# A change to a kernel

A Trainium2 kernel in Tile. Each change is traced through the code before it is run; then its result is given, and at the end why.

## The reference

~~~python
import jax, jax.numpy as jnp
from jax import lax
import numpy as np
D_MODEL = 1024
BATCH = 1
SEQ = 1024
DEPTH = 2
N_MIXERS = 2
N_A_LAYERS = (DEPTH + 1) // 2
N_B_LAYERS = DEPTH // 2
HGRN_EXPAND = 128
HGRN_HEADS = D_MODEL // HGRN_EXPAND
HGRN_HEAD_K = HGRN_EXPAND
HGRN_HEAD_V = D_MODEL // HGRN_HEADS
HGRN_CHUNK = 32
CONV_WIDTH = 31
D_FF = 4 * D_MODEL
DEEPNORM_ALPHA = (2.0 * DEPTH) ** 0.25
DEEPNORM_BETA = (8.0 * DEPTH) ** -0.25
LN_EPS = 1e-5
RMS_EPS = 1e-6
GATE_EPS = 1e-6
kernel_name = "hgrn2_conformer_interleaved_deepnorm"
def layer_norm(x, g, b):
    x32 = x.astype(jnp.float32)
    mu = jnp.mean(x32, axis=-1, keepdims=True)
    var = jnp.mean(jnp.square(x32 - mu), axis=-1, keepdims=True)
    y = (x32 - mu) * lax.rsqrt(var + LN_EPS) * g.astype(jnp.float32) + b.astype(jnp.float32)
    return y.astype(x.dtype)
def chunkwise_gated_recurrence(q, k, v, b):
    C = q.shape[-2]
    causal = jnp.tril(jnp.ones((C, C), dtype=bool))[:, :, None]
    def step(S, inp):
        qc, kc, vc, bc = inp
        diff = bc[..., :, None, :] - bc[..., None, :, :]
        decay = jnp.where(causal, jnp.exp(jnp.where(causal, diff, 0.0)), 0.0)
        scores = jnp.einsum('bhtd,bhsd,bhtsd->bhts', qc, kc, decay)
        o = (jnp.einsum('bhts,bhsv->bhtv', scores, vc)
             + jnp.einsum('bhtd,bhdv->bhtv', qc * jnp.exp(bc), S))
        b_last = bc[..., -1:, :]
        S = (jnp.exp(b_last)[..., 0, :, None] * S
             + jnp.einsum('bhsd,bhsv->bhdv', kc * jnp.exp(b_last - bc), vc))
        return S, o
    S0 = jnp.zeros(q.shape[1:3] + (q.shape[-1], v.shape[-1]), jnp.float32)
    _, o = lax.scan(step, S0, (q, k, v, b))
    return o
def hgrn2_mixer(h, w_in, lb, norm_g, w_out):
    B_, S_, D = h.shape
    H, dk, dv, C = HGRN_HEADS, HGRN_HEAD_K, HGRN_HEAD_V, HGRN_CHUNK
    nC = S_ // C
    proj = h @ w_in
    q, fz, v, g = jnp.split(proj, 4, axis=-1)
    q = jax.nn.silu(q.astype(jnp.float32))
    lb32 = lb.astype(jnp.float32)
    f = lb32 + (1.0 - lb32) * jax.nn.sigmoid(fz.astype(jnp.float32))
    log_f = jnp.log(jnp.maximum(f, GATE_EPS))
    k = 1.0 - f
    def to_chunks(t, d):
        return t.astype(jnp.float32).reshape(B_, nC, C, H, d).transpose(1, 0, 3, 2, 4)
    qc, kc, vc = to_chunks(q, dk), to_chunks(k, dk), to_chunks(v, dv)
    bc = jnp.cumsum(to_chunks(log_f, dk), axis=-2)
    o = chunkwise_gated_recurrence(qc, kc, vc, bc)
    o = o.transpose(1, 0, 3, 2, 4).reshape(B_, S_, H, dv)
    o = o * lax.rsqrt(jnp.mean(jnp.square(o), axis=-1, keepdims=True) + RMS_EPS)
    o = o * norm_g.astype(jnp.float32).reshape(H, dv)
    o = o.reshape(B_, S_, D) * jax.nn.silu(g.astype(jnp.float32))
    return o.astype(h.dtype) @ w_out
def conformer_conv_mixer(h, w_pw1, b_pw1, w_dw, b_dw, ln_g, ln_b, w_pw2, b_pw2):
    u = h @ w_pw1 + b_pw1
    a, gate = jnp.split(u, 2, axis=-1)
    u = a * jax.nn.sigmoid(gate)
    u = lax.conv_general_dilated(
        u, w_dw[:, None, :].astype(u.dtype), window_strides=(1,), padding=[(CONV_WIDTH - 1, 0)],
        dimension_numbers=('NWC', 'WIO', 'NWC'), feature_group_count=D_MODEL) + b_dw
    u = jax.nn.silu(layer_norm(u, ln_g, ln_b))
    return u @ w_pw2 + b_pw2
def setup_inputs(seed: int = 0) -> dict:
    key = jax.random.key(seed)
    ks = jax.random.split(key, 20)
    D, F, K = D_MODEL, D_FF, CONV_WIDTH
    beta = DEEPNORM_BETA
    def nrm(k, shape, scale):
        return jax.random.normal(k, shape, jnp.float32) * scale
    x = nrm(ks[0], (BATCH, SEQ, D), 1.0)
    ln_mix_g = 1.0 + nrm(ks[1], (DEPTH, D), 0.02)
    ln_mix_b = nrm(ks[2], (DEPTH, D), 0.02)
    ln_ffn_g = 1.0 + nrm(ks[3], (DEPTH, D), 0.02)
    ln_ffn_b = nrm(ks[4], (DEPTH, D), 0.02)
    ffn_w1 = nrm(ks[5], (DEPTH, D, F), D ** -0.5 * beta)
    ffn_w2 = nrm(ks[6], (DEPTH, F, D), F ** -0.5 * beta)
    col_scale = jnp.concatenate([jnp.ones((2 * D,), jnp.float32), jnp.full((D,), beta, jnp.float32),
                                 jnp.ones((D,), jnp.float32)])
    a_w_in = nrm(ks[7], (N_A_LAYERS, D, 4 * D), D ** -0.5) * col_scale
    a_lb_logits = nrm(ks[8], (N_A_LAYERS, D), 0.5)
    a_norm_g = 1.0 + nrm(ks[9], (N_A_LAYERS, D), 0.02)
    a_w_out = nrm(ks[10], (N_A_LAYERS, D, D), D ** -0.5 * beta)
    b_w_pw1 = nrm(ks[11], (N_B_LAYERS, D, 2 * D), D ** -0.5)
    b_b_pw1 = nrm(ks[12], (N_B_LAYERS, 2 * D), 0.02)
    b_w_dw = nrm(ks[13], (N_B_LAYERS, K, D), K ** -0.5)
    b_b_dw = nrm(ks[14], (N_B_LAYERS, D), 0.02)
    b_ln_g = 1.0 + nrm(ks[15], (N_B_LAYERS, D), 0.02)
    b_ln_b = nrm(ks[16], (N_B_LAYERS, D), 0.02)
    b_w_pw2 = nrm(ks[17], (N_B_LAYERS, D, D), D ** -0.5 * beta)
    b_b_pw2 = nrm(ks[18], (N_B_LAYERS, D), 0.02)
    return {"x": x, "ln_mix_g": ln_mix_g, "ln_mix_b": ln_mix_b, "ln_ffn_g": ln_ffn_g, "ln_ffn_b": ln_ffn_b,
            "ffn_w1": ffn_w1, "ffn_w2": ffn_w2,
            "a_w_in": a_w_in, "a_lb_logits": a_lb_logits, "a_norm_g": a_norm_g, "a_w_out": a_w_out,
            "b_w_pw1": b_w_pw1, "b_b_pw1": b_b_pw1, "b_w_dw": b_w_dw, "b_b_dw": b_b_dw,
            "b_ln_g": b_ln_g, "b_ln_b": b_ln_b, "b_w_pw2": b_w_pw2, "b_b_pw2": b_b_pw2}
def reference(x, ln_mix_g, ln_mix_b, ln_ffn_g, ln_ffn_b, ffn_w1, ffn_w2,
              a_w_in, a_lb_logits, a_norm_g, a_w_out,
              b_w_pw1, b_b_pw1, b_w_dw, b_b_dw, b_ln_g, b_ln_b, b_w_pw2, b_b_pw2):
    lb_soft = jax.nn.softmax(a_lb_logits.astype(jnp.float32), axis=0)
    lb_all = jnp.cumsum(lb_soft, axis=0) - lb_soft[0]
    for i in range(DEPTH):
        j = i // N_MIXERS
        if i % N_MIXERS == 0:
            mix = hgrn2_mixer(x, a_w_in[j], lb_all[j], a_norm_g[j], a_w_out[j])
        else:
            mix = conformer_conv_mixer(x, b_w_pw1[j], b_b_pw1[j], b_w_dw[j], b_b_dw[j],
                                       b_ln_g[j], b_ln_b[j], b_w_pw2[j], b_b_pw2[j])
        x = layer_norm(DEEPNORM_ALPHA * x + mix, ln_mix_g[i], ln_mix_b[i])
        ff = jnp.square(jax.nn.relu(x @ ffn_w1[i])) @ ffn_w2[i]
        x = layer_norm(DEEPNORM_ALPHA * x + ff, ln_ffn_g[i], ln_ffn_b[i])
    return x
_drawn_inputs = setup_inputs
def setup_inputs(seed=0):
    import zlib
    import numpy as np
    out = dict(_drawn_inputs(seed))
    spreads = {}
    factors = {'a_norm_g': 8.0,
     'b_b_pw1': 8.0,
     'b_b_dw': 7.133,
     'b_ln_g': 8.0,
     'b_ln_b': 8.0,
     'b_b_pw2': 4.16}
    for name, (base, spread) in spreads.items():
        noise = np.random.default_rng([zlib.crc32(name.encode()), seed]).standard_normal(out[name].shape)
        drawn = base * np.exp(spread * noise) if base else spread * noise
        out[name] = __import__('jax').numpy.asarray(drawn.astype(out[name].dtype))
    for name, factor in factors.items():
        out[name] = (out[name] * factor).astype(out[name].dtype)
    return out
~~~

## The kernel

This version passes the check below. Parts that the changes do not touch are left out, as marked.

~~~python
from contextlib import ExitStack
from math import prod
import concourse.bass as bass
import concourse.tile as tile
from concourse import mybir
from concourse.masks import make_identity
F32 = mybir.dt.float32
F32R = mybir.dt.float32r
I32 = mybir.dt.int32
AF = mybir.ActivationFunctionType
ALU = mybir.AluOpType
PSUM = bass.MemoryType.PSUM
P = 128
# ... lines 14 to 16 left out
H = 8
HT = 512
NTB = HT // P
TAPS = 31
PAD = TAPS - 1
NFC = 8
ALPHA = 4.0 ** 0.25
LN_EPS = 1e-5
RMS_EPS = 1e-6
GATE_EPS = 1e-6
QSCALE = 2.0**-30
# ... lines 28 to 34 stand in the diff
class Ring:
    def __init__(self, views):
        self.views, self.at = list(views), 0
    def __call__(self):
        self.at += 1
        return self.views[(self.at - 1) % len(self.views)]
class Slots:
    def __init__(self, nc, vector, slots, raws=None, spare=None, rate=0, when=()):
        self.nc, self.vector, self.slots, self.raws = nc, vector, slots, raws
        self.queue, self.todo, self.behind = [], [], []
        self.spare, self.rate, self.when, self.made = spare, rate, when, 0
    def plan(self, aps):
        self.todo.extend(aps)
    def split(self, slot, raw, c=slice(None)):
        self.nc.scalar.copy(out=slot[:, 0, c], in_=raw[:, c])
        self.vector.tensor_tensor(out=slot[:, 1, c], in0=raw[:, c], in1=slot[:, 0, c].bitcast(F32), op=ALU.subtract)
    def load(self, pieces=1):
        src, slot = self.todo.pop(0), self.slots()
        self.queue.append(slot)
        if isinstance(src, tuple):
            for i in range(2):
                self.nc.sync.dma_start(out=slot[:, i].bitcast(F32), in_=src[i])
            yield
            return
        raw = self.raws() if self.raws else slot[:, 1].bitcast(F32)
        if self.behind:
            self.nc.gpsimd.tensor_copy(out=raw[:, :1], in_=self.behind.pop())
        step = 1024 // pieces
        for i in range(pieces):
            c = slice(i * step, (i + 1) * step)
            self.nc.sync.dma_start(out=raw[:, c], in_=src[:, c])
            self.split(slot, raw, c)
            yield
        self.count(slot)
    def count(self, slot):
        if self.spare:
            self.made += 1
            if self.made in self.when and self.made * self.rate // 8 > (self.made - 1) * self.rate // 8:
                self.spare(slot[:, 1, :1].bitcast(F32))
    def ahead(self, n):
        while self.todo and len(self.queue) < n:
            for _ in self.load():
                pass
    def take(self, n=1):
        self.ahead(n)
        got, self.queue = self.queue[:n], self.queue[n:]
        return got
class Forms(Slots):
    def __init__(self, nc, vector, slots, raws, sums, spare=None, rate=0, when=()):
        super().__init__(nc, vector, slots, raws, spare, rate, when)
        self.sums = sums
    def form(self, raw):
        slot = self.slots()
        self.split(slot, raw)
        self.queue.append(slot)
        self.count(slot)
    def add(self, x, y, out=None):
# ... lines 92 to 94 left out
    def unit(self, aps, skip=0):
# ... lines 96 to 99 left out
        for x in a[skip:2]:
            self.form(x)
            yield
        s1 = self.add(a[2], a[3])
        s2 = self.add(s1, a[0])
        self.form(s2)
        yield
        self.form(s1)
        yield
        s2 = self.add(s2, a[1], s2)
        self.form(self.add(a[0], a[2], a[2]))
        yield
        self.form(s2)
        yield
        self.form(a[3])
        yield
    def ahead(self, n):
        while self.todo and len(self.queue) < n:
            units = self.todo[0]
            if isinstance(units[0], tuple):
                units = self.todo[0] = [self.unit(*u) for u in units]
# ... lines 121 to 148 stand in the diff
    def __getattr__(self, name):
        op = getattr(self.engine, name)
        def timed(*args, **kw):
            self.clock[0] += self.cost(name, args, kw)
            return op(*args, **kw)
        return timed
WAIT = object()
class Background:
    def __init__(self):
        self.jobs, self.pooled, self.chores = [], [], []
        self.pe, self.dve, self.pool, self.margin, self.hold = [0.0], [0.0], [0.0], 0.0, False
    def pump(self):
        now = self.pe[0] - self.margin
        while True:
            busy = False
            for jobs, clock in ((self.pooled, self.pool), (self.jobs, self.dve)):
                if jobs and clock[0] < now and not (self.hold and clock is self.pool):
                    busy |= self.step(jobs)
# ... lines 167 to 171 left out
    def step(jobs):
        at = next(jobs[0], jobs)
# ... lines 174 to 177 left out
        for jobs in (self.pooled, self.jobs):
# ... lines 179 to 183 left out
    def done(self):
# ... lines 185 to 194 left out
def body(ctx, tc, d, out):
    nc = tc.nc
    cst = ctx.enter_context(tc.tile_pool(name="cst", bufs=1))
    stat = ctx.enter_context(tc.tile_pool(name="stat", bufs=4))
    dram = ctx.enter_context(tc.tile_pool(name="dram", bufs=1, space=bass.MemoryType.DRAM))
    space = ctx.enter_context(tc.tile_pool(name="space", bufs=1)).ring(KBYTES * 1024)
    banks = ctx.enter_context(tc.tile_pool(name="ps", bufs=1, space=PSUM)).tile([P, 8, HT], F32, name="ps")
    edge = [0]
    def view(kb, shape, dt=F32, name="t"):
        at, top = int(kb * 1024), KBYTES * 1024
        if at < edge[0]:
            if edge[0] < top:
                space.tile([P, (top - edge[0]) // 4], F32, name="gap")
            edge[0] = 0
        if at > edge[0]:
            space.tile([P, (at - edge[0]) // 4], F32, name="gap")
        edge[0] = at + (prod(shape) + 7) // 8 * 32
        return space.tile([P, *shape], dt, name=name)
    def ring(kbs, shape, name, dt=F32):
        return Ring([view(kb, shape, dt, name) for kb in kbs])
    def run(kb, n, size):
        return [kb + i * size for i in range(n)]
    def slots(kbs, name):
        return ring(kbs, (2, 1024), name, F32R)
    def raws(kbs, name="raw"):
        return ring(kbs, (1024,), name)
    def bank(ids):
        return Ring([banks[:, i] for i in ids])
    class Room:
        def __init__(self, parts, want):
            self.rings = {}
            parts = [list(p) for p in parts]
            for name, (shape, n, *dt) in sorted(want.items(), key=lambda w: -prod(w[1][0])):
                kb, at = (prod(shape) + 7) // 8 / 32, []
                for _ in range(n):
                    part = next(p for p in parts if p[1] - p[0] >= kb)
                    at.append(part[0])
                    part[0] += kb
                self.rings[name] = ring(at, shape, name, *dt)
        def __call__(self, name):
            return self.rings[name]()
# ... lines 236 to 239 left out
    rings = {"mm": bank((0, 1, 2)), "aux": bank((3, 4))}
# ... lines 241 to 244 left out
    def product(ps, parts, start=True):
# ... lines 246 to 266 left out
    def half_x(kb, name):
        return view(kb, (2, KB, HT), F32R, name)
    order = ExitStack()
    order.enter_context(tc.manual_schedule(engines={mybir.EngineType.PE, mybir.EngineType.Pool, mybir.EngineType.SP}))
    par = cst.tile([P, NPAR], F32, name="par")
    ident = cst.tile([P, P], F32, name="ident")
    wide_t, rows = (HT,), (NTB, P)
    XF, VS, VO = {}, {}, {}
    x00, x10, x01, x11, t6 = [view(kb, (4, HT), F32, "xr") for kb in run(112, 5, 8)]
    a0, a1, a2, a3, s7 = [view(kb, (2, 1024), F32, "vr") for kb in run(152, 5, 8)]
    vd = [[dram.tile([P, NTB, HT], F32, name=f"vd{m}{n}") for n in range(2)] for m in range(2)]
    ticks, waiting = [0], []
    def later(n, job):
        if n:
            waiting.append((ticks[0] + n, job))
        else:
            job()
    def tick(n=1):
        for _ in range(n):
            ticks[0] += 1
# ... lines 287 to 306 stand in the diff
    def form_x(i):
        XF[i] = view({1: 0, 2: 16, 6: 32, 5: 48, 7: 64, 3: 80, 4: 96}[i], (2, 4, HT), F32R, f"xf{i}")
    def form_v(i):
        at = {1: (80, 88), 2: (96, 104), 5: (192, 200), 6: (208, 80), 7: (192, 200), 3: (208, 184), 4: (192, 200)}[i]
        VS[i] = [view(kb, (2, 1024), F32R, "vw") for kb in at]
    def outs_v(i):
        VO[i] = [view({1: 64, 6: 144, 5: 112, 4: 136}[i] + 2 * t, wide_t, F32, "vo") for t in range(NTB)]
    def cut_x(i, raw, ks=range(4)):
        if i not in XF:
            form_x(i)
        for k in ks:
            cut(XF[i][:, 0, k], XF[i][:, 1, k], raw[:, k])
    def cut_v(i, raw):
        form_v(i)
        for j in range(2):
            cut(VS[i][j][:, 0], VS[i][j][:, 1], raw[:, j])
    def load_x(raw, n, k0):
        for k in (0, 2):
            nc.sync.dma_start(out=raw[:, k : k + 2], in_=d["xT"][n, :, k0 + k : k0 + k + 2, :])
    def load_v(raw, m, i0):
        for j in range(2):
            nc.sync.dma_start(out=raw[:, j], in_=d["wv"][2 * m + i0 // 2, j])
    def v_form(i):
        return [[(two(XF[i], k, slice(t * P, (t + 1) * P)), two(VS[i][k // 2], slice((k % 2) * HT, (k % 2 + 1) * HT))) for k in range(4)] for t in range(NTB)]
    def v_out(i, t):
        ps = banks[:, 4 + t] if i in (2, 5, 3) else banks[:, t]
        o = VO[{1: 1, 2: 1, 6: 6, 3: 6, 5: 5, 7: 5, 4: 4}[i]][t]
        if i in (1, 6, 5):
            nc.scalar.copy(out=o, in_=ps)
            return
        if i == 4:
            nc.scalar.activation(o, ps, AF.Copy, scale=-1.0)
        elif i == 7:
            vector.scalar_tensor_tensor(out=o, in0=o, scalar=-1.0, in1=ps, op0=ALU.mult, op1=ALU.subtract)
        else:
# ... lines 342 to 355 stand in the diff
    load_x(x10, 0, 4)
    load_v(a1, 0, 2)
    form_x(1)
    form_v(1)
    outs_v(1)
    for k in range(4):
        c = slice((k % 2) * HT, (k % 2 + 1) * HT)
        cut(XF[1][:, 0, k], XF[1][:, 1, k], x00[:, k])
        cut(VS[1][k // 2][:, 0, c], VS[1][k // 2][:, 1, c], a0[:, k // 2, c])
    products([banks[:, t] for t in range(NTB)], v_form(1))
    load_x(x01, 1, 0)
    load_v(a2, 1, 0)
# ... lines 368 to 377 stand in the diff
    qs = cst.tile([P, 1], F32, name="qs")
# ... lines 379 to 454 stand in the diff
    count = {"at": 0}
    qk, gates, vts = {}, {}, {}
    def mul(o, a, b):
        vector.tensor_tensor(out=o, in0=a, in1=b, op=ALU.mult)
    def cutout(t, at, dims):
        return bass.AP(tensor=t.tensor, offset=t.offset + at, ap=[t.ap[0], *dims])
# ... lines 461 to 467 stand in the diff
        Q, K = B[:, 0], B[:, 1]
        vt = vts.pop(2 * h + half)
        load_values(2 * h + half + 1)
        F = p1("f")
        vector.tensor_scalar(out=F, in0=K, scalar1=GATE_EPS, scalar2=None, op0=ALU.max)
        nc.scalar.activation(K, K, AF.Identity, bias=qs, scale=-QSCALE)
        mul(Q, Q, F)
        T = p1("T")
        totals = {1: F}
        at = 0
        for n in (2, 4, 8, 16, 32, 64, 128):
            totals[n] = T[:, at : at + HT // n]
            at += HT // n
# ... lines 481 to 494 left out
        rt, kd = p1("rt"), p1("kd")
# ... lines 496 to 527 left out
        kt = p1("kt")
# ... lines 529 to 531 left out
        state = carry.pop(h) if half else None
        for c in range(NTB):
# ... lines 534 to 539 left out
            if half == 0 or c < NTB - 1:
# ... lines 541 to 547 left out
                state = new
# ... lines 549 to 554 left out
        sq = p1("sq")
# ... lines 556 to 567 left out
        on = p1("u" if h == H - 1 else "on")
# ... lines 569 to 602 left out
    def pair_product(p, i, f, st):
        kind, j = PAIRS[p]
        ps = banks[:, st["banks"]["a" if i == 2 else "b" if i in (5, 3) else "z"]]
        for k in range(4):
# ... lines 607 to 611 left out
            if k < 3:
                slot()
        if i in (1, 6, 5):
            if i == 5:
                gate_some(True)
            st[i] = p1("t")
            nc.scalar.copy(out=st[i], in_=ps)
        elif i == 2:
            vector.tensor_tensor(out=st[1], in0=st[1], in1=ps, op=ALU.add)
            settled(kind, j, 0, 0, st[1])
        elif i == 7:
            vector.scalar_tensor_tensor(out=st[5], in0=st[5], scalar=-1.0, in1=ps, op0=ALU.mult, op1=ALU.subtract)
            settled(kind, j, 1, 1, st[5])
        elif i == 3:
            vector.tensor_tensor(out=st[6], in0=st[6], in1=ps, op=ALU.add)
            settled(kind, j, 0, 1, st[6])
# ... lines 628 to 640 stand in the diff
        one[2] += 1
        if next(one[1], one) is one:
            done.add(one[0])
            active.remove(one)
        return True
    def slot():
        tick()
        pace[0] += pace[1]
        while pace[0] >= 1:
            pace[0] = pace[0] - 1 if step() else 0.0
    def gate_out(h, half):
        u, g = p1("u"), gates.pop((h, half))
        nc.sync.dma_start(out=u, in_=od[h][half])
        def rest():
            mul(u, u, g)
            nc.sync.dma_start(out=zd[half][:, h, :], in_=u)
            stored.add((h, half))
        pending.append(rest)
        later(6, lambda: pending and pending[0] is rest and pending.pop(0)())
    pending, stored = [], set()
    def gate_some(force=False):
        for h, half in sorted(gates):
# ... lines 663 to 684 left out
    def tail(i):
# ... lines 686 to 692 left out
        elif i == 7:
            wb.ahead(3)
            back.append(ring(run(64, 8, 2), wide_t, "back"))
            assert len(stored) == 2 * H - 4
            gated(0, range(H - 2))
        elif i == 3:
            for half in range(2):
                u, g = back[0](), gates.pop((H - 2, half))
                nc.sync.dma_start(out=u, in_=od[H - 2][half])
                mul(u, u, g)
                into(half, H - 2, u)
        elif i == 4:
            wb.ahead(4)
            last_head(0)
            wa_raw.append(raws((80, 84)))
            wa.ahead(4)
    def last_head(half):
        assert (H - 1, half) in done
        u, g = lastly[half], gates.pop((H - 1, half))
# ... lines 712 to 738 stand in the diff
        pace[1] = 240 / 308 if p else 0.0
        for i in ORDER:
            if kind == "q" and i == 2:
                while any(a[0][0] <= j - 3 for a in active) or recs and recs[0][0] <= j - 3:
# ... lines 743 to 750 stand in the diff
        if kind == "q":
            recs += [(j, 0), (j, 1)]
    ws = [wb.take(4), wa.take(4)]
    early_out = ((0, 0), (1, 0), (2, 0))
    for (t, n), ps in zip(early_out, (banks[:, i] for i in range(3))):
# ... lines 756 to 764 left out
    gated(1, range(H - 2))
    last_head(1)
    tick(100)
    assert not waiting and not pending
    order.close()
    def split(hi, lo, ps, scale=None):
        if scale is None:
            nc.scalar.copy(out=hi, in_=ps)
            vector.tensor_tensor(out=lo, in0=ps, in1=hi.bitcast(F32), op=ALU.subtract)
        else:
            nc.scalar.activation(hi, ps, AF.Copy, scale=scale)
            vector.scalar_tensor_tensor(out=lo, in0=ps, scalar=scale, in1=hi.bitcast(F32), op0=ALU.mult, op1=ALU.subtract)
# ... lines 777 to 784 left out
    def rstd_of(bs):
        mv = stat.tile([P, 5], F32, tag="mv", name="mv")
# ... lines 787 to 790 left out
    def moments(yt):
# ... lines 792 to 794 left out
        mv = rstd_of(bs)
# ... lines 796 to 799 left out
        m = stat.tile([P, 5], F32, tag="mv", name="mv")
# ... lines 801 to 824 left out
    def blocks(name, layer, c):
# ... lines 826 to 839 left out
    for half in range(2):
# ... lines 841 to 851 left out
    def x1_form(t, i, src=None, k=0):
# ... lines 853 to 862 left out
    for half in range(2):
# ... lines 864 to 880 left out
    class Up:
        def __init__(self):
            self.zs, self.ws = bank((0, 1, 2, 5)), bank((6, 7))
            self.c = ring(run(56, 4, 2), wide_t, "c")
            self.hr = ring(run(168, 2, 8), (2, 2, HT), "hr")
            self.t = ring(run(184, 4, 2), (2, 256), "ht")
            self.of = {}
# ... lines 888 to 896 left out
        def form(self, c, i, f, copies=None, late=False):
            u = self.of.setdefault(c, {})
            for q in range(2):
                parts = [(two(f, slice((q * 4 + k) * P, (q * 4 + k + 1) * P)), two(xf[i], k)) for k in range(4)]
                if i == 1:
                    u["z", q] = self.zs()
                if i in (2, 5):
                    u["w", q] = self.ws()
                ps = u["w" if i in (2, 5, 3) else "z", q]
                product(ps, parts, i in (1, 2, 5))
                if i in (1, 6, 5):
                    t = u[i, q] = (copies or self.c)()
                    nc.scalar.copy(out=t, in_=ps)
                elif i == 4:
                    self.put(u["h", q], 1, 0, self.c(), ps, -1.0)
                else:
                    t = u[{2: 1, 7: 5, 3: 6}[i], q]
                    vector.tensor_tensor(out=t, in0=t, in1=ps, op=ALU.add)
                    if i == 2:
                        if not late:
                            self.first(u, q)
                        continue
                    m, n, scale = {7: (1, 1, -1.0), 3: (0, 1, 1.0)}[i]
                    self.put(u["h", q], m, n, t, t, scale)
            if i == 4:
                for q in range(2):
                    b = [[u["h", q][:, k, :, n * 256 : (n + 1) * 256] for n in range(2)] for k in range(2)]
                    t = {i: self.t() for i in (5, 6, 7, 4)}
                    forms_of(b, lambda i: t[i])
                    for i, src in ((1, b[0][0]), (2, b[1][0]), (3, b[1][1]), *t.items()):
                        store(0, c, i, q, src)
                del self.of[c]
    def up_half(layer, c, half, w, st, xt):
# ... lines 930 to 933 left out
        for j in range(4):
# ... lines 935 to 940 left out
            at = slice(j % 2 * 4 + j // 2, j % 2 * 4 + j // 2 + 3, 2)
            nc.scalar.activation(mine[:, at], r.rearrange("p (a n) -> p a n", a=2), AF.Square)
        if half == 0:
            nc.sync.dma_start(out=ha[c].rearrange("p (a n) -> p a n", n=256), in_=hr)
            return
        b = [[hr[:, k * 4 + n * 2 : k * 4 + n * 2 + 2] for n in range(2)] for k in range(2)]
        t = {i: st["t"]() for i in (5, 6, 7, 4)}
# ... lines 948 to 957 stand in the diff
        place = {1: (0, 0, ALU.add), 2: (0, 0, ALU.add), 6: (0, 1, ALU.add), 5: (1, 1, ALU.subtract), 7: (1, 1, ALU.subtract)}
        place.update({3: (0, 1, ALU.add), 4: (1, 0, ALU.subtract)})
        def one(gi, i, f, h, start=False):
            half, tb = divmod(gi, 2)
            def tok(q):
                return slice(q * HT + half * 256 + tb * P, q * HT + half * 256 + (tb + 1) * P)
            parts = [(two(hp, tok(q)), two(fp, slice(q * HT, (q + 1) * HT))) for fp, hp in zip(f, h) for q in range(2)]
            product((w if i in (2, 5, 3) else z)[gi], parts, start)
        def into(gi, i):
            half, tb = divmod(gi, 2)
            m, n, op = place[i]
            yv, ps = y[half][:, n * 2 + tb, m * HT : (m + 1) * HT], (w if i in (2, 5, 3) else z)[gi]
            if i in (1, 6, 5, 4):
                vector.scalar_tensor_tensor(out=yv, in0=yv, scalar=ALPHA, in1=ps, op0=ALU.mult, op1=op)
            else:
                vector.tensor_tensor(out=yv, in0=yv, in1=ps, op=op)
        for i in ORDER:
            for c in range(NFC if i != 4 else 2):
                f, h = fw.take(), fh.take()
# ... lines 977 to 984 left out
            if i == 3:
                rings["aux"] = bank((4, 5))
                rows = [lambda gi=gi: after(gi // 2, 2 + gi % 2) for gi in range(4)]
# ... lines 988 to 1005 left out
    def spare(after):
        if not hold:
            return
        slot, raw = hold
# ... lines 1010 to 1018 left out
        if ahead:
            name, at = ahead.pop(0)
# ... lines 1021 to 1024 left out
    fw = Forms(nc, vector, slots((144, 152, 48, 112, 120), "fw"), raws(run(192, 4, 4)), raws(run(160, 2, 4), "sum"), spare, 3, range(44))
    fw.todo = [[(blocks("w1q", 0, c), 2 if c < 2 else 0)] for c in range(NFC)]
    up = Up()
    def x1_late(t):
        turn(y[1][:, t, :], xf[3], t, 4, 4)
        tt[t].update(forms_of(yb[t], lambda i: t7s(), (7,)))
# ... lines 1031 to 1035 left out
    up.form(0, 1, early[0].take(1)[0])
    up.form(0, 2, early[1].take(1)[0], late=True)
    up.form(1, 1, early[1].take(1)[0], ring((208, 210), wide_t, "c1"))
    fw.ahead(1)
    up.form(1, 2, early[2].take(1)[0], late=True)
    up.settle(0)
    fw.ahead(3)
    up.ws = bank((6, 7, 3, 4))
    for c in range(NFC):
        for i in ORDER[2 if c < 2 else 0 :]:
            (f,) = fw.take(1)
            fw.ahead(3)
# ... lines 1048 to 1058 stand in the diff
        for half in range(2):
            for t in range(NTB):
                nc.gpsimd.tensor_copy(out=y[half][:, t, :1], in_=after)
                nc.sync.dma_start(out=y[half][:, t, :], in_=kept[half][t])
    xa, xb = half_x(64, "xa"), half_x(112, "xb")
    x2T, sT, x3T = [xa, xb], [xa, xb], [xa, None]
    def to_conv(half, t):
        def normed():
            if half == 0 and t % 2:
                norm(y[half][:, t, :], g, b)
            else:
                act_norm(y[half][:, t, :], g, b, (wa if half else fw).raws(), x2T[0][:, 1, KB - 1, 2 * P - 1 : 2 * P].bitcast(F32) if half else None)
# ... lines 1071 to 1073 left out
        else:
            bg.chores.append(normed)
        bg.chores.append(lambda: turn(y[half][:, t, :], x2T[half], t, 0, KB))
    wa = Slots(nc, vector, slots([192, 200, 208, 96, 104, 176], "wa"), raws(run(20, 3, 4)))
    steps = [(w[:-1], int(w[-1])) for w in SEQ.split()]
# ... lines 1079 to 1098 left out
    def pointwise(half, j):
# ... lines 1100 to 1116 left out
        sums = {}
# ... lines 1118 to 1138 left out
    def convolve(half, j, u, sums, other):
# ... lines 1140 to 1166 left out
        late.append(back)
    def normalise(half):
        for job in conv[KB * half : KB * half + KB]:
            bg.flush(job)
        while late:
            late.pop(0)()
        mv = stat.tile([P, NTB, 5], F32, tag="mv4", name="mv", bufs=2)
        for t in range(NTB):
            vector.bn_aggr(mv[:, t, 0:2], cs[half][:, t])
        vector.tensor_scalar(out=mv[:, :, 2:3], in0=mv[:, :, 1:2], scalar1=LN_EPS, scalar2=None, op0=ALU.add)
# ... lines 1177 to 1182 stand in the diff
                cv = ct[half][:, t, n * HT : (n + 1) * HT]
                if n == 0 and t % 2:
                    vector.tensor_scalar(out=cv, in0=cv, scalar1=mv[:, t, 3:4], scalar2=mv[:, t, 4:5], op0=ALU.mult, op1=ALU.add)
                else:
                    nc.scalar.activation(cv, cv, AF.Identity, bias=mv[:, t, 4:5], scale=mv[:, t, 3:4])
    def finish(half):
        st = sT[half]
        def one(j):
            pt = rings["aux"]()
# ... lines 1192 to 1195 left out
            gj, bj = par[:, CLG + j : CLG + j + 1], par[:, CLB + j : CLB + j + 1]
            nc.scalar.activation(sg, pt, AF.Sigmoid, bias=bj, scale=gj)
            nc.scalar.activation(z, pt, AF.Identity, bias=bj, scale=gj)
            vector.tensor_tensor(out=z, in0=z, in1=sg, op=ALU.mult)
            split(st[:, 0, j, :], st[:, 1, j, :], z)
# ... lines 1201 to 1226 left out
    for op, i in steps:
        if op + str(i) in ("P10", "S0", "S1", "UA0", "UB0"):
            bg.done()
# ... lines 1230 to 1236 left out
        elif op == "N":
            normalise(i)
        elif op == "F":
            finish(i)
        elif op == "S":
            second(i)
        elif op == "UA":
            up_half(1, i, 0, wa, stA, x3T[0])
        else:
            if i == 0:
# ... lines 1247 to 1253 stand in the diff
                fh.ahead(2)
            up_half(1, i, 1, wa, stB, x3T[1])
    y = ct
    g, b = gain(120, "ln_ffn", 1)
    junk = view(8, (1024,), F32, "junk")
    def last_norm(half, t):
        yt, r0 = y[half][:, t, :], half * HT + t * P
        if (half, t) not in ((1, 0), (1, 1)):
# ... lines 1262 to 1265 left out
        def end():
            for n in range(2):
                c = slice(n * HT, (n + 1) * HT)
                vector.scalar_tensor_tensor(out=yt[:, c], in0=yt[:, c], scalar=mu, in1=g[:, c], op0=ALU.subtract, op1=ALU.mult)
                vector.scalar_tensor_tensor(out=yt[:, c], in0=yt[:, c], scalar=rs, in1=b[:, c], op0=ALU.mult, op1=ALU.add)
                nc.sync.dma_start(out=out[r0 : r0 + P, c], in_=yt[:, c])
        return end
    down_all(y, fw, fh, last_norm)
def _layout(inputs):
# ... lines 1275 to 1294 left out
    w2 = i["ffn_w2"].reshape(2, NFC, 2, 2, P, 2, HT)
# ... lines 1296 to 1315 left out
def kernel(**inputs):
# ... lines 1317 to 1320 left out
    for name, a in _layout(inputs).items():
        arrays[f"in_{name}_dram"] = a
        aps[name] = nc.dram_tensor(f"in_{name}_dram", a.shape, mybir.dt.from_np(a.dtype), kind="ExternalInput").ap()
# ... lines 1324 to 1328 left out
~~~

## The check

Each version is built for the chip and then run in the instruction-level simulator with its race detector on. The run must end, and the outputs must be finite and agree with the reference within bounds. A version can fail by a data race, a semaphore race, a deadlock, NaN or inf, wrong values, a read of memory that it has not written, or a refusal by the build. The simulator fills memory that was never written with NaN and refuses most reads of bytes that still belong to an earlier tile. Tile gives a tile its slot at its first write; tiles of one tag take their slots in the order in which the code first writes them, while other ready work may be reordered; a deadlock over slots is found when the kernel is built.

## Change 1, to the kernel above

~~~diff
--- before.py
+++ after.py
@@ -28,7 +28,7 @@
 NRM, LB, BPW1, BDW, CLG, CLB, TAP = 0, 8, 16, 32, 40, 48, 56
 NPAR = TAP + KB * TAPS
 KBYTES = 220
-PAIRS = [("q", 0), ("q", 1), ("q", 2), ("g", 0), ("q", 3), ("q", 4), ("g", 1), ("q", 5), ("q", 6), ("g", 2), ("q", 7), ("g", 3)]
+PAIRS = [("q", 0), ("q", 1), ("q", 2), ("q", 3), ("g", 0), ("q", 4), ("q", 5), ("g", 1), ("q", 6), ("q", 7), ("g", 2), ("g", 3)]
 NPOOL = 12
 SEQ = "P00 P01 P02 P03 P04 P05 P06 P07 P10 P11 P12 P13 N0 P14 F0 P15 S0 P16 P17 UA0 UA1 UA2 UA3 UA4 N1 UA5 F1 UA6 S1 UA7 UB0 UB1 UB2 UB3 UB4 UB5 UB6 UB7"
 ORDER = (1, 2, 6, 5, 7, 3, 4)
@@ -121,28 +121,6 @@
             if all([next(u, units) is None for u in units]):
                 continue
             self.todo.pop(0)
-class Blocks(Slots):
-    def __init__(self, blocks, *rest):
-        super().__init__(*rest)
-        self.blocks = blocks
-    def load(self, pieces=1):
-        (i, c), slot = self.todo.pop(0), self.slots()
-        self.queue.append(slot)
-        w, pair = self.blocks[c]
-        srcs = {1: (w[0], w[2]), 2: (w[1], w[3]), 6: (pair[0], w[3]), 5: (w[2], w[3]), 7: (pair[0],), 3: (pair[0], pair[1]), 4: (w[3],)}[i]
-        got = [self.raws() for _ in srcs]
-        for raw, src in zip(got, srcs):
-            self.nc.sync.dma_start(out=raw, in_=src)
-        if i in (1, 2):
-            self.split(slot, got[0])
-            self.vector.tensor_tensor(out=got[1], in0=got[1], in1=got[0], op=ALU.add)
-            self.nc.sync.dma_start(out=pair[i - 1], in_=got[1])
-        else:
-            if len(got) > 1:
-                self.vector.tensor_tensor(out=got[0], in0=got[0], in1=got[1], op=ALU.add)
-            self.split(slot, got[0])
-        yield
-        self.count(slot)
 class Clocked:
     def __init__(self, engine, clock, cost):
         self.engine, self.clock, self.cost = engine, clock, cost
@@ -287,20 +265,29 @@
             for at, job in [w for w in waiting if w[0] <= ticks[0]]:
                 waiting.remove((at, job))
                 job()
-    def pair_sums(t, w, gap, half=False):
-        n = 1 if half else 2
+    def value_sums(t, w, gap):
         def flat(x):
             return x.rearrange("a p n -> p a n")
-        nc.sync.dma_start(out=flat(t)[:, 0:2], in_=flat(w)[:, 0 : 4 : n] if n == 2 else flat(w)[:, 0:2])
-        if n == 2:
-            nc.sync.dma_start(out=flat(t)[:, 2:4], in_=flat(w)[:, 0:2])
-        parts = [lambda: nc.gpsimd.dma_start(out=flat(t)[:, 0:2], in_=flat(w)[:, 2:4], accum_op=ALU.add)]
-        for i in (2, 3) if n == 2 else (1,):
-            parts.append(lambda i=i: nc.gpsimd.dma_start(out=flat(t)[:, i], in_=flat(t)[:, i - 1], accum_op=ALU.add, max_dma_last_dim=4096))
-        parts.append(lambda: summed.append(t))
+        nc.sync.dma_start(out=flat(t), in_=flat(w)[:, 0:2])
+        later(gap, lambda: nc.gpsimd.dma_start(out=flat(t), in_=flat(w)[:, 2:4], accum_op=ALU.add))
+        later(2 * gap, lambda: nc.gpsimd.dma_start(out=flat(t)[:, 1], in_=flat(t)[:, 0], accum_op=ALU.add, max_dma_last_dim=4096))
+    sums = {}
+    def block_sums(name, layer, c, after=None, gap=0):
+        t = sums[name, layer, c] = dram.tile([4, P, 1024], F32, name=f"sum_{name}{layer}{c}")
+        v, w = t.rearrange("a p n -> p a n"), d[name][layer, c].rearrange("a p n -> p a n")
+        if after is not None:
+            nc.sync.dma_start(out=t[0:4:2, 0, 0:1], in_=after)
+        nc.sync.dma_start(out=v[:, 0:2], in_=w[:, 0:4:2])
+        later(gap // 2, lambda: nc.sync.dma_start(out=v[:, 2:4], in_=w[:, 0:2]))
+        parts = [lambda: nc.gpsimd.dma_start(out=v[:, 0:2], in_=w[:, 2:4], accum_op=ALU.add)]
+        for i in (2, 3):
+            parts.append(lambda i=i: nc.gpsimd.dma_start(out=v[:, i], in_=v[:, i - 1], accum_op=ALU.add, max_dma_last_dim=4096))
         for i, part in enumerate(parts):
-            later((min(i, len(parts) - 2) + 1) * gap, part)
-    summed = []
+            later((i + 1) * gap, part)
+    to_sum = [(*of, c) for of in (("w2", 0), ("w2", 1)) for c in range(NFC)]
+    def form(name, layer, c, i):
+        w, t = d[name][layer, c], sums[name, layer, c]
+        return {1: w[0], 2: w[1], 6: t[2], 5: t[1], 7: t[0], 3: t[3], 4: w[3]}[i]
     def cut(hi, lo, raw):
         nc.scalar.copy(out=hi, in_=raw)
         vector.tensor_tensor(out=lo, in0=raw, in1=hi.bitcast(F32), op=ALU.subtract)
@@ -342,14 +329,15 @@
             vector.tensor_tensor(out=o, in0=o, in1=ps, op=ALU.add)
         m, n = {2: (0, 0), 3: (0, 1), 7: (1, 1), 4: (1, 0)}[i]
         nc.sync.dma_start(out=vd[m][n][:, t, :], in_=o)
-    def v_products(i):
+    def v_products(i, jobs=()):
         for t, parts in enumerate(v_form(i)):
             product(banks[:, 4 + t] if i in (2, 5, 3) else banks[:, t], parts, i in (1, 2, 5))
             v_out(i, t)
-            if t == 3 and i in (2, 5, 6):
-                p = {2: 0, 5: 1, 6: 2}[i]
-                pair_sums(psum[p], d["wp"][p], 8)
+            if t < len(jobs):
+                jobs[t]()
             tick(4)
+    early_order = ExitStack()
+    early_order.enter_context(tc.manual_schedule(engines={mybir.EngineType.DVE, mybir.EngineType.Activation}))
     for k in range(4):
         nc.sync.dma_start(out=x00[:, k], in_=d["xT"][0, :, k, :])
         nc.sync.dma_start(out=a0[:, k // 2, (k % 2) * HT : (k % 2 + 1) * HT], in_=d["wv"][0, k // 2, :, (k % 2) * HT : (k % 2 + 1) * HT])
@@ -368,10 +356,9 @@
     load_v(a3, 1, 2)
     load_x(x11, 1, 4)
     nc.sync.dma_start(out=par, in_=d["par"])
-    psum = [dram.tile([4, P, HT], F32, name=f"psum{p}") for p in range(12)]
     vsum = dram.tile([2, 2, P, 1024], F32, name="vsum")
     for j in range(2):
-        pair_sums(vsum[:, j], d["wv"][:, j], 4, True)
+        value_sums(vsum[:, j], d["wv"][:, j], 4)
     make_identity(nc, ident)
     nhalf = cst.tile([P, 8], F32, name="nhalf")
     nc.gpsimd.memset(nhalf, -0.5)
@@ -379,76 +366,93 @@
     nc.gpsimd.memset(qs, QSCALE)
     def power_m_half(dst, src, n):
         nc.gpsimd.tensor_tensor(out=dst, in0=src, in1=nhalf[:, :n], op=ALU.pow)
-    cut_x(2, x10)
-    cut_v(2, a1)
-    for t in range(NTB):
-        v_out(1, t)
     def add_v(out, x, y):
         for j in range(2):
             vector.tensor_tensor(out=out[:, j], in0=x[:, j], in1=y[:, j], op=ALU.add)
     def sum_v(out, i):
         for j in range(2):
             nc.sync.dma_start(out=out[:, j], in_=vsum[i, j])
+    def diff(out, x, y, ks):
+        for k in ks:
+            vector.tensor_tensor(out=out[:, k], in0=x[:, k], in1=y[:, k], op=ALU.subtract)
+    def minus(out, x, y, ks):
+        for k in ks:
+            vector.scalar_tensor_tensor(out=out[:, k], in0=x[:, k], scalar=-1.0, in1=y[:, k], op0=ALU.mult, op1=ALU.subtract)
+    cut_x(2, x10)
+    cut_v(2, a1)
     for k in range(4):
-        vector.tensor_tensor(out=x00[:, k], in0=x00[:, k], in1=x01[:, k], op=ALU.subtract)
+        diff(x00, x00, x01, (k,))
         cut_x(5, x00, (k,))
     add_v(a2, a2, a3)
+    for t in range(NTB):
+        v_out(1, t)
     cut_v(5, a2)
-    v_products(2)
-    for k in range(4):
-        vector.scalar_tensor_tensor(out=t6[:, k], in0=x00[:, k], scalar=-1.0, in1=x11[:, k], op0=ALU.mult, op1=ALU.subtract)
-        cut_x(6, t6, (k,))
-    add_v(a0, a2, a0)
-    cut_v(6, a0)
+    def x6(*ks):
+        for k in ks:
+            minus(t6, x00, x11, (k,))
+            cut_x(6, t6, (k,))
+    def x7(*ks):
+        for k in ks:
+            diff(x01, x11, x01, (k,))
+            cut_x(7, x01, (k,))
+    def x4(*ks):
+        for k in ks:
+            minus(x10, t6, x10, (k,))
+            cut_x(4, x10, (k,))
+    v_products(2, [lambda: x6(0, 1), lambda: x6(2, 3), lambda: add_v(a0, a2, a0), lambda: cut_v(6, a0)])
     outs_v(5)
+    assert not waiting
     sum_v(s7, 0)
     sum_v(a1, 1)
-    v_products(5)
-    for k in range(4):
-        vector.tensor_tensor(out=x01[:, k], in0=x11[:, k], in1=x01[:, k], op=ALU.subtract)
-        cut_x(7, x01, (k,))
-    cut_v(7, s7)
-    for k in range(4):
-        vector.scalar_tensor_tensor(out=x10[:, k], in0=t6[:, k], scalar=-1.0, in1=x10[:, k], op0=ALU.mult, op1=ALU.subtract)
-    outs_v(6)
-    v_products(6)
-    cut_x(3, x11)
-    cut_v(3, a1)
-    outs_v(4)
-    v_products(7)
-    cut_x(4, x10)
     lg = par[:, LB : LB + H]
     sm = cst.tile([P, 4, H], F32, name="sm")
     lb, oml, nrm = cst.tile([P, H], F32, name="lb"), cst.tile([P, H], F32, name="oml"), cst.tile([P, H], F32, name="nrm")
-    vector.tensor_tensor(out=sm[:, 0], in0=lg, in1=lg, op=ALU.subtract)
-    nc.scalar.activation(sm[:, 1], sm[:, 0], AF.Exp)
-    vector.reciprocal(sm[:, 2], sm[:, 1])
-    vector.tensor_tensor(out=sm[:, 3], in0=sm[:, 1], in1=sm[:, 2], op=ALU.mult)
-    vector.tensor_tensor(out=lb, in0=sm[:, 3], in1=sm[:, 3], op=ALU.subtract)
-    vector.tensor_scalar(out=oml, in0=lb, scalar1=-1.0, scalar2=1.0, op0=ALU.mult, op1=ALU.add)
-    vector.tensor_scalar(out=nrm, in0=par[:, NRM : NRM + H], scalar1=1.0 / QSCALE, scalar2=None, op0=ALU.mult)
+    def bounds():
+        vector.tensor_tensor(out=sm[:, 0], in0=lg, in1=lg, op=ALU.subtract)
+        nc.scalar.activation(sm[:, 1], sm[:, 0], AF.Exp)
+        vector.reciprocal(sm[:, 2], sm[:, 1])
+        vector.tensor_tensor(out=sm[:, 3], in0=sm[:, 1], in1=sm[:, 2], op=ALU.mult)
+        vector.tensor_tensor(out=lb, in0=sm[:, 3], in1=sm[:, 3], op=ALU.subtract)
+        vector.tensor_scalar(out=oml, in0=lb, scalar1=-1.0, scalar2=1.0, op0=ALU.mult, op1=ALU.add)
+        vector.tensor_scalar(out=nrm, in0=par[:, NRM : NRM + H], scalar1=1.0 / QSCALE, scalar2=None, op0=ALU.mult)
+    v_products(5, [lambda: x4(0, 1), lambda: x4(2, 3), bounds])
+    outs_v(6)
+    v_products(6, [lambda: x7(0, 1), lambda: x7(2, 3), lambda: cut_v(7, s7)])
+    v_products(7, [lambda: cut_x(3, x11, (0, 1)), lambda: cut_x(3, x11, (2, 3)), lambda: cut_v(3, a1)])
+    outs_v(4)
     od = [[dram.tile([P, HT], F32, name=f"od{h}{n}") for n in range(2)] for h in range(H)]
     zd = [dram.tile([P, H, HT], F32, name=f"zd{n}") for n in range(2)]
-    praw, vs = ring(run(112, 5, 2), wide_t, "pr"), ring(run(122, 3, 2), rows, "v")
     fs = ring((152, 156, 128, 132), (2, HT), "fs", F32R)
-    made, loaded = [], []
-    def load_form():
-        n = forms[0]
-        if n == 7 * len(PAIRS):
+    free = [view(kb, wide_t, F32, "pr") for kb in run(112, 5, 2)]
+    total = view(122, wide_t, F32, "total")
+    made, blocks_of, at_block, at_form = [], {}, [0], [0]
+    def load_block():
+        p, b = divmod(at_block[0], 4)
+        if p < len(PAIRS) and free:
+            at_block[0] += 1
+            raw = blocks_of[p, b] = free.pop(0)
+            nc.sync.dma_start(out=raw, in_=d["wp"][p, b])
+    def make_form():
+        p, i = divmod(at_form[0], 7)
+        if p == len(PAIRS):
             return
-        forms[0] += 1
-        p, i = n // 7, ORDER[n % 7]
-        w, t = d["wp"][p], psum[p]
-        assert i in (1, 2, 4) or any(x is t for x in summed)
-        loaded.append(praw())
-        nc.sync.dma_start(out=loaded[-1], in_={1: w[0], 2: w[1], 6: t[2], 5: t[1], 7: t[0], 3: t[3], 4: w[3]}[i])
-    def make_form():
-        if loaded:
-            s, raw = fs(), loaded.pop(0)
-            cut(s[:, 0], s[:, 1], raw)
-            made.append(s)
-            load_form()
-    forms = [0]
+        at_form[0] += 1
+        i, b, s = ORDER[i], [blocks_of.get((p, k)) for k in range(4)], fs()
+        hi, lo = s[:, 0], s[:, 1]
+        def plus(out, x, y):
+            vector.tensor_tensor(out=out, in0=x, in1=y, op=ALU.add)
+        if i == 6:
+            plus(total, b[0], b[3])
+            plus(b[1], b[1], total)
+        elif i == 5:
+            plus(b[2], b[2], b[3])
+        cut(hi, lo, total if i == 6 else b[{1: 0, 2: 1, 5: 2, 7: 0, 3: 1, 4: 3}[i]])
+        if i == 2:
+            plus(b[0], b[0], b[2])
+        made.append(s)
+        if i in (5, 7, 3, 4):
+            free.append(b[{5: 2, 7: 0, 3: 1, 4: 3}[i]])
+            load_block()
     rps = {"pd": 3, "pe": 4, "pc": 5, "po": 6}
     def ps1(name):
         return banks[:, 7, :P] if name == "pst" else banks[:, rps[name]].rearrange("p (a b) -> p a b", a=NTB)
@@ -461,7 +465,7 @@
     def load_values(i):
         if i < 2 * H:
             h, half = divmod(i, 2)
-            vts[i] = view(168, rows, F32, "v") if i == 2 * H - 1 else vs()
+            vts[i] = view(176, rows, F32, "v") if i == 2 * H - 1 else vs()
             nc.sync.dma_start(out=vts[i], in_=vd[h // 4][half][:, :, h % 4 * P : (h % 4 + 1) * P])
     def recurrence(h, half):
         B = qk[h, half]
@@ -628,13 +632,17 @@
         else:
             settled(kind, j, 1, 0, None, ps)
         slot()
-    recs, active, done, pace = [], [], set(), [0.0, 0.0]
+    recs, active, done, pace, alone = [], [], set(), [0.0, 0.0], [False]
     def step():
         if recs and (not active or len(active) == 1 and active[0][2] >= 7):
             at = recs.pop(0)
             active.append([at, recurrence(*at), 0])
         if not active:
             return False
+        if len(active) == 1 and (recs or active[0][0] == (0, 0)):
+            alone[0] = not alone[0]
+            if alone[0]:
+                return True
         one = active[0]
         if len(active) == 2 and active[0][2] - active[1][2] > 7:
             one = active[1]
@@ -712,27 +720,28 @@
         mul(u, u, g)
         into(half, H - 1, u)
     for _ in range(5):
-        load_form()
-    for _ in range(4):
-        make_form()
-    v_products(3)
-    cut_v(4, a3)
-    v_products(4)
-    fs.views += [view(kb, (2, HT), F32R, "fs") for kb in (136, 140)]
+        load_block()
+    v_products(3, [lambda: cut_v(4, a3), make_form, make_form])
+    v_products(4, [make_form])
+    early_order.close()
+    fs.views += [view(kb, (2, HT), F32R, "fs") for kb in (160, 164)]
+    make_form()
     p1 = Room(
-        ((144, 152), (160, KBYTES)),
+        ((144, 152), (168, KBYTES)),
         {
-            "qk": ((2, HT), 6), "kd": ((2, HT), 1), "t": (wide_t, 4), "sq": (wide_t, 2), "at": (rows, 2), "f": (wide_t, 2), "T": (wide_t, 2),
-            "kt": (rows, 1), "o": (rows, 2), "on": (wide_t, 1), "u": (wide_t, 2), "mask": ((3, P), 1), "rt": ((P,), 1), "state": ((P,), 2),
+            "qk": ((2, HT), 6), "t": (wide_t, 4), "sq": (wide_t, 2), "at": (rows, 2), "T": (wide_t, 2),
+            "kt": (rows, 1), "o": (rows, 1), "v": (rows, 1), "on": (wide_t, 1), "u": (wide_t, 2), "mask": ((3, P), 1), "rt": ((P,), 1), "state": ((P,), 2),
         },
     )
+    vs = ring((124, 126), rows, "v")
+    vs.views += p1.rings["v"].views
+    p1.rings.update(Room(((136, 144),), {"kd": ((2, HT), 1), "f": (wide_t, 2)}).rings)
     mask = p1("mask")
     at_ = [p1("at") for _ in range(2)]
     nc.sync.dma_start(out=mask, in_=d["mask"])
     for t in at_:
         nc.gpsimd.memset(t, 0.0)
     load_values(0)
-    make_form()
     for p, (kind, j) in enumerate(PAIRS):
         st = {"banks": dict(turn_of)}
         turn_of = {"z": turn_of["a"], "a": turn_of["b"], "b": turn_of["z"]}
@@ -743,8 +752,8 @@
                     step()
             pair_product(p, i, made.pop(0), st)
             make_form()
-            if i == 6 and p + 3 < len(PAIRS):
-                pair_sums(psum[p + 3], d["wp"][p + 3], 12)
+            if (7 * p + ORDER.index(i)) % 8 == 1 and p < len(PAIRS) - 1:
+                block_sums(*to_sum.pop(0), gap=12)
             gate_some()
             if p == len(PAIRS) - 1:
                 tail(i)
@@ -948,10 +957,8 @@
         forms_of(b, lambda i: t[i])
         for i, src in ((1, b[0][0]), (2, b[1][0]), (3, b[1][1]), *t.items()):
             store(layer, c, i, None, src)
-    def down_weights(layer):
-        return [(d["w2"][layer, c], [dram.tile([P, 1024], F32, name=f"pair{layer}{c}{k}") for k in range(2)]) for c in range(NFC)]
     def plan_down(layer, fw, fh):
-        fw.plan([(i, c) for i in ORDER for c in range(NFC)])
+        fw.plan([form("w2", layer, c, i) for i in ORDER for c in range(NFC)])
         fh.plan([hf[layer][c][i] for i in ORDER for c in range(NFC)])
     def down_all(y, fw, fh, after, then=None, first=None):
         z, w = [banks[:, gi] for gi in range(4)], [banks[:, 4 + gi] for gi in range(4)]
@@ -1048,11 +1055,13 @@
             if (c, i) == (0, 7):
                 bg.done()
             up.form(c, i, f)
+        if c in (1, 3, 5, 7):
+            block_sums(*to_sum.pop(0), f[:2, 1, :1].bitcast(F32))
         if c == 0:
             up.settle(1)
             hold += [view(208, (2, 1024), F32, "spare"), view(216, (1024,), F32, "next")]
     y = [view(32 + 16 * h, (NTB, D), F32, "y") for h in range(2)]
-    fw = Blocks(down_weights(0), nc, vector, slots([112, 120, 144, 152, 128, 136, 168], "dw"), raws([192, 196, 200, 204, 160, 164], "dr"), spare, 5, range(12, 56))
+    fw = Slots(nc, vector, slots([112, 120, 144, 152, 128, 136, 168], "dw"), raws([192, 196, 200, 204, 160, 164], "dr"), spare, 5, range(12, 56))
     fh = Slots(nc, vector, slots([0, 8, 16, 24, 96, 104, 176], "dh"))
     g, b = gain(184, "ln_ffn", 0)
     def residual(after):
@@ -1177,6 +1186,9 @@
         nc.gpsimd.tensor_tensor(out=mv[:, :, 3:4], in0=mv[:, :, 2:3], in1=nhalf[:, :NTB].rearrange("p (a b) -> p a b", b=1), op=ALU.pow)
         vector.scalar_tensor_tensor(out=mv[:, :, 4:5], in0=mv[:, :, 0:1], scalar=-1.0, in1=mv[:, :, 3:4], op0=ALU.mult, op1=ALU.mult)
         normed[0] = 1
+        if half == 1:
+            for of in to_sum:
+                block_sums(*of, mv[:2, 0, 4:5])
         gate[1] = [mv[:, 0, 4:5]] * 2
         for n in range(2):
             for t in range(NTB):
@@ -1247,7 +1259,7 @@
                 wa.raws = raws((184, 188))
                 stB = {"hr": ring(run(0, 2, 16), (8, 2, 256), "hb"), "r": ring(run(128, 2, 2), wide_t, "r"), "t": ring(run(112, 4, 4), (2, 2, 256), "ht")}
             if i == NFC - 2:
-                fw = Blocks(down_weights(1), nc, vector, slots([64, 72, 144, 152, 200, 208, 112], "dw"), raws([132, 136, 140, 104, 108, 176], "dr"))
+                fw = Slots(nc, vector, slots([64, 72, 144, 152, 200, 208, 112], "dw"), raws([132, 136, 140, 104, 108, 176], "dr"))
                 fh = Slots(nc, vector, slots([80, 88, 160, 168, 96, 16, 24], "dh"))
                 plan_down(1, fw, fh)
                 fw.ahead(2)
~~~

### Trace

1. The diff in order.
 - `PAIRS`: q3, q5 and q7 move earlier, g0, g1 and g2 later.
 - `Blocks` and `down_weights` go. `block_sums`, `sums`, `to_sum` and `form` arrive, with DRAM tiles [4, P, 1024].
 - `pair_sums` becomes `value_sums`, and the `psum` DRAM tiles go.
 - `v_products` takes jobs, and `early_order` fixes the DVE and Activation order.
 - The x and v differences, `bounds` and the `outs_v` calls move.
 - `load_form`/`praw` become `load_block`/`make_form`, with five 2 KB views at 112-122 and `total` at 122.
 - `fs` gains 160/164 instead of 136/140. The Room changes, `o` drops to one, `kd` and `f` go to 136-144, `vs` moves to 124/126 plus a Room slot, and the last value view moves from 168 to 176.
 - `step` gets a stall called `alone`.
 - `block_sums` is called in the pair loop, in the up loop and in `normalise(1)`. The down weights use `Slots`.

2. `value_sums`. t0=w0 and t1=w1, then += w2, w3, then t1 += t0. This gives w0+w2 and the sum of all four, as the removed `half=True` path did. The jobs fall at ticks 4 and 8. `v_products(2)` ticks 16, so `assert not waiting` holds and both sums are in the code before `sum_v` reads them. A DMA reading what another wrote needs the completion wait, since the Trainium skill (DMA page) gives no order on a queue. All accesses are to the one tracked tile `vsum`, so that wait is generated.

3. Early memory, in KB.
 - `x6` reads x00 and x11 in jobs 0 and 1 of product 2. `outs_v(5)` takes 112-120 (x00) afterwards, and nothing reads x00 again.
 - `cut_v(6, a0)` writes 208 and 80. 80 held VS[1][0], consumed by product 1.
 - `x4` in product 5 reads t6 and x10, and writes XF[4] at 96-112 over VS[2], finished in product 2. `outs_v(6)` at 144-152 over t6 comes after both `x4` jobs.
 - `x7` in product 6 writes 64-80 over VO[1], whose last use is `v_out(2, t)`. `cut_v(7, s7)` takes 192-208 from VS[5], finished.
 - In product 7, XF[3] at 80-96 replaces VS[6][1], whose product is done. VS[3] takes 208 and 184, and s7 was already read by `cut_v(7, s7)`.
 - `outs_v(4)` at 136-144 covers x11 after `cut_x(3, ...)`.
 No live bytes are lost.

4. Are the signs right after the move? x00 becomes x00-x01, t6 = -x00-x11, x10 = -t6-x10, x01 = x11-x01. Each is the removed expression, and x10 and x01 are first rewritten after `cut_x(2, x10)` and `diff(x00, x00, x01)`. a2 is a2+a3 before a0 = a2+a0. The PSUM order stays 2, 5, 6, 7, 3, 4, so banks 0-3 and 4-7 accumulate as before.

5. Can fixing DVE and Activation deadlock? Each queue follows the code, and every printed producer precedes its consumer in it: x and v cuts before their products, copies of `v_out` after. No wait points backward.

6. `make_form`, first pair. Five loads give (0,0)..(0,3) and (1,0). Form 1 cuts w0. Form 2 cuts w1, then b0=w0+w2. Form 6: total = w0+w2+w3 and b1 = all four, after form 2 was cut. Form 5: b2=w2+w3. Forms 7, 3 and 4 cut b0, b1 and w3. These equal the old t[2], t[1], t[0], t[3], w[3]. Buffers freed at 5, 7, 3 and 4 load (1,1), (1,2), (1,3) and (2,0), so pair 1 has all four before its form 1. The last pair finds `p < len(PAIRS)` false for further loads, and `make_form` returns after 84.

7. `fs` ring. Three forms are made on four views, then two views are added. The fourth form takes index 3, the next ones 160 and 164, then 152 again. Four are outstanding, and `made.pop(0)` with its product precedes each `make_form`. Six slots suffice. 160-168 was a1, read by `cut_v(3, a1)`.

8. Space of the Room. qk takes 144, 148, 168, 172, 176, 180. The sixteen 2 KB views (t 4, sq 2, at 2, T 2, kt, o, v, on, u 2) run 184-216. mask reaches 217.5, rt 218, the two states 219. The limit is 220: 219*1024 = 224256 of 225280 bytes. The second Room fills 136-144 exactly (4+2+2), and `vs` ends at 128, where `fs` starts.

9. Does the value view at 176 hit a live qk? It is qk index 4. If slots are drawn once per (head, half), the last two are 14%6=2 and 15%6=3, and index 4 last served (5,0). The old 168 was also index 4. When `load_values(15)` runs from (7,0), the first-in stepping has (5,0) finished. The qk draw itself is left out.

10. `o` with one view. Two recurrences can be active, and the newer starts when the older has made 7 steps. `step` keeps the older first until the lead exceeds 7, so the lead stays about 7 until it ends. A single `o` is right if first write to last read spans fewer steps. kd and kt already had one view each. The lines using `o` are left out, so this stays open.

11. The stall. It applies to (0,0) alone, or to a lone one below 7 steps with others queued, and advances on alternate calls, so no `while` loop spins for ever. After pair 9 both halves of head 7 are queued, one pair earlier than before, leaving 56 slots at 240/308, about 43 steps, against about 22 before. `assert (H - 1, half) in done` has more room, not less. g2 is now pair 10, and `assert len(stored) == 2 * H - 4` at form 7 of pair 11 follows several `gate_some` calls and a forced one. Its body is not printed.

12. `block_sums` count. 7p+index over 0..76 with remainder 1 gives 1, 9, ..., 73: ten. The up loop gives four, and `normalise(1)` the final two: sixteen. Layer 0 is complete before its plan, and N1 precedes UB6, where `plan_down(1, ...)` looks them up. Jobs at gap 12 fall at 6, 12, 24 and 36 ticks in dependent order, and none is left after `tick(100)`.

13. Values and shapes. v0=w0+w2, v1=w2+w3, v2=w0+v1, v3=w1+v2. `form` matches the removed `srcs` sums. The `after` DMA is [2,1] to [2,1] and touches rows 0 and 2, later overwritten by both loads. `f` has five slots with three queued, so it is intact when read. `mv[:2, 0, 4:5]` was written just before. The accumulating DMAs are issued from gpsimd, as the Trainium skill (DMA page) demands.

14. Names. `sums` in `pointwise` and `convolve` is local or a parameter. `Slots` receives raws, spare, rate and when in its own order. No printed line still uses `praw`, `psum`, `summed` or `Blocks`.

15. Weighing. No fault follows from printed lines. The riskiest new access is the in-place block sums in `make_form`, closed by cutting b1 before form 6 changes it and by `free.append` only after the last cut. Open remain the single `o`, the tail views against 136-144, and the two asserts. The forecast is that the version passes.

Verdict before the run: it passes the check (chance of passing: 75 in 100).

### Result

The version passed the check. It also gave the right result on a Trainium2 chip.

## Why change 1 passed

A near version gave wrong values:

~~~text
output 0 (1, 1024, 1024): relative error 6.253e-01 (under 2e-2 is asked for); farthest at (0, 823, 76): 1.3651602268218994 for -2.102964401245117
~~~

From that version to this one:

~~~diff
--- before.py
+++ after.py
@@ -400,8 +400,9 @@
             minus(x10, t6, x10, (k,))
             cut_x(4, x10, (k,))
-    sum_v(a1, 1)
-    sum_v(s7, 0)
     v_products(2, [lambda: x6(0, 1), lambda: x6(2, 3), lambda: add_v(a0, a2, a0), lambda: cut_v(6, a0)])
     outs_v(5)
+    assert not waiting
+    sum_v(s7, 0)
+    sum_v(a1, 1)
     lg = par[:, LB : LB + H]
     sm = cst.tile([P, 4, H], F32, name="sm")
~~~

The place that the near version broke is the read of `vsum`. `value_sums` writes only `flat(w)[:, 0:2]` at once. Both accumulating DMAs are deferred by `later(gap, ...)` and `later(2 * gap, ...)` with gap 4, so the code writes them only when `tick` reaches them.

The passing version calls `v_products(2, ...)` first. Its four `tick(4)` calls give 16 ticks, enough for the jobs due after 4 and 8. `assert not waiting` confirms this before `sum_v(s7, 0)` and `sum_v(a1, 1)`.

The near version wrote both `sum_v` calls ahead of `v_products(2, ...)`. The reads then precede the accumulations in program order, and Tile keeps that order. s7 gets block 0 instead of blocks 0 plus 2, and a1 gets block 1 instead of all four. `cut_v(7, s7)` and `cut_v(3, a1)` feed these into two of the seven products. The bytes are initialised and every access is ordered, so the result is finite and no race is reported. That fits the message's relative error of 6.253e-01, which names no buffer; the differing lines do.

The rule comes from the code: a deferred job exists in the program only once the tick that runs it has been traced.

The trace in hindsight. Step 2 decided it: it counted 16 ticks against jobs at 4 and 8 and named `assert not waiting` before the reads. Step 15 ranked the in-place sums in `make_form` as riskiest, while the near version broke at `sum_v`, which step 2 had already closed. Steps 9, 10 and 11 rested partly on left-out lines: the qk draw, the uses of `o`, and the body of `gate_some`. The pass, in the simulator and on a chip, settles these for this version: the single `o`, the value view at 176, and the asserts on `done` and `stored`.

To carry over. When writes to a DRAM tile are deferred by a trace-time tick counter and its readers are moved, count the ticks traced before each read. Tile orders accesses as the code writes them, so a read traced too early gets partial sums without any race.
